# A change to a kernel

A Trainium2 kernel in raw Bass. Each change is traced through the code before it is run; then its result is given, and at the end why.

## The inputs

From the reference program:

~~~python
D_MODEL = 2048
BATCH = 1
SEQ = 256
DEPTH = 1
GLA_HEADS = 4
GLA_KW = D_MODEL // 2
GLA_VW = D_MODEL
GLA_DK = GLA_KW // GLA_HEADS
GLA_DV = GLA_VW // GLA_HEADS
GATE_RANK = 16
GATE_NORM = 16.0
CHUNK = 64
CONV_W = D_MODEL
CONV_K = 3
FFN_HIDDEN = 4 * D_MODEL
EPS = 1e-6
_WIDTHS = (GLA_KW, GLA_KW, GLA_VW, GLA_VW, GATE_RANK, CONV_W, CONV_W, CONV_W, D_MODEL, D_MODEL)
IN_COLS = GLA_KW * 2 + GLA_VW * 2 + GATE_RANK + CONV_W * 3 + D_MODEL * 2
HEAD_DIM = 64
MIX_WIDTH = D_MODEL
N_HEADS_A = (MIX_WIDTH // 2) // HEAD_DIM
N_HEADS_B = (MIX_WIDTH // 2) // HEAD_DIM
WIDTH_A = N_HEADS_A * HEAD_DIM
WIDTH_B = N_HEADS_B * HEAD_DIM
IN_WIDTH = 4 * WIDTH_A + 4 * WIDTH_B
DILATED_CONFIGS = ((128, 1), (512, 4), (2048, 16))
NUM_BUCKETS = 32
T5_MAX_DISTANCE = 1024
GRID_W = 64
NA_ROWS = 8
NA_COLS = 16
NA_COL_BLOCKS = GRID_W // NA_COLS
NA_KEY_COLS = 2 * NA_COLS
DEEPNORM_ALPHA = (2.0 * DEPTH) ** 0.25
DEEPNORM_BETA = (8.0 * DEPTH) ** -0.25
LN_EPS = 1e-5
def setup_inputs(seed=0):
    out = dict(first_inputs(seed))
    for name, value in second_inputs(seed + 1).items():
        if name != "x":
            out[name + "_2"] = value
    return out
def setup_inputs(seed=0):
    import zlib
    import numpy as np
    out = dict(_drawn_inputs(seed))
    spreads = {}
    factors = {'b_gate': 8.0,
     'g_gla_norm': 8.0,
     'g_ffn': 3.442,
     'g_final': 2.777,
     't5_bias_2': 8.0,
     'na_rpb_2': 5.137,
     'ln_bias_2': 2.84}
    for name, (base, spread) in spreads.items():
        noise = np.random.default_rng([zlib.crc32(name.encode()), seed]).standard_normal(out[name].shape)
        drawn = base * np.exp(spread * noise) if base else spread * noise
        out[name] = jnp.asarray(drawn.astype(out[name].dtype))
    for name, factor in factors.items():
        out[name] = (out[name] * factor).astype(out[name].dtype)
    return out
~~~

## The kernel

This version passes the check below. Parts that the changes do not touch are left out, as marked.

~~~python
import numpy as np
import concourse.bass as bass
from concourse import mybir
from contextlib import ExitStack
D = 2048
EPS = 1e-6
LN_EPS = 1e-5
ALPHA = 2.0 ** 0.25
G_MIX, B_GATE, G_GLA, CONV, G_FFN, G_FIN = 0, 16, 24, 28, 76, 92
UNITS = ([("q", j) for j in range(2)] + [("k", j) for j in range(2)] + [("v", j) for j in range(4)]
         + [("ga", j) for j in range(4)] + [("r", j) for j in range(4)] + [("ya", j) for j in range(4)]
         + [(n, j) for j in range(4) for n in ("cc", "cx", "cb")]
         + [("gb", j) for j in range(4)] + [("yb", j) for j in range(4)] + [("wo", j) for j in range(4)]
         + [(n, 4 * q + j) for q in range(4) for n in ("up", "down") for j in range(4)]
         + [(n, g) for g in range(4) for n in ("q2", "k2", "v2")]
         + [("y", g) for g in range(4)] + [("out", j) for j in range(4)])
UI = {key: u for u, key in enumerate(UNITS)}
NS = 4 * len(UNITS)
LATER = {"q": ("turn_qk",), "k": ("turn_qk",), "r": ("turn_r",), "cx": ("turn_cx", "conv0", "conv1"), "cb": ("mul_cb",),
         "yb": ("turn_yb",), "wo": ("turn_wo",), "up": ("turn_up",), "q2": ("none", "turn_qk2"),
         "k2": ("turn_qk2",), "y": ("none", "turn_y")}
LEVELS = (128, 64, 32, 16, 8, 4, 2, 1)
def spans(m):
    if m == 0:
        return [(2, 0, 128)]
    return [(0, 0, 0), (1, 128, 128)]
# ... lines 27 to 96 left out
    if job in ("t5", "lr", "lr_turn", "lr_back"):
# ... lines 98 to 112 left out
def tmp_use(job, a):
    if job == "post" and UNITS[a][0] in ("q", "k", "r", "cc", "cb", "yb", "up", "q2", "k2", "y"):
        return [a]
    if job in ("turn_wo", "turn_x2"):
        return [a]
    return []
SN = {}
TN = {}
def number():
    order = [("vg",)] + [("x", g, b) for g in range(4) for b in range(2)] + [("vr",)]
    tmps = []
    for s in range(NS):
        for job, a in jobs(s):
            order += side_uses(job, a)
            tmps += tmp_use(job, a)
    for n, key in enumerate(order):
        SN[key] = n
    for n, u in enumerate(tmps):
        TN[u] = n
    return tmps
TMPS = number()
def two_block_program(nc, T, C, out):
# ... lines 135 to 137 left out
    ALU = mybir.AluOpType
    ACT = mybir.ActivationFunctionType
    AX = mybir.AxisListType
    ctx = ExitStack()
    with ctx:
        KB = 1024
# ... lines 144 to 150 left out
        def at(name, reg, off, shape, dt=f32):
            return nc.alloc_sbuf_tensor_at(name, shape, dt, offset=region[reg] + off)
        def small(name, shape, dt=f32, bytes_=4):
            n = bytes_
            for s in shape[1:]:
                n *= s
            t = nc.alloc_sbuf_tensor_at(name, shape, dt, offset=misc[0])
            misc[0] += (n + 31) // 32 * 32
            return t
        raw = [at(f"raw{i}", "raw", 8 * KB * i, [128, 4, 512]) for i in range(3)]
        whi = [at(f"whi{i}", "hi", 8 * KB * i, [128, 4, 512], f32r) for i in range(3)]
        wlo = [at(f"wlo{i}", "lo", 8 * KB * i, [128, 4, 512], f32r) for i in range(3)]
        A_hi, A_lo = (at("setA_" + n, "A", o, [128, 16, 256], f32r) for n, o in (("hi", 0), ("lo", 16 * KB)))
        B_hi, B_lo = (at("setB_" + n, "B", o, [128, 16, 256], f32r) for n, o in (("hi", 0), ("lo", 16 * KB)))
        tmp = [at(f"tmp{i}", "tmp", 4 * KB * i, [128, 2, 512]) for i in range(3)]
        X0 = at("X0", "X", 0, [128, 2, D])
        QK = at("QK", "X", 0, [128, 8, 256])
        SC = at("SC", "X", 8 * KB, [128, 3, 4, 128])
        X1 = at("X1", "X", 0, [128, 2, D])
        bia = [at(f"bia{i}", "X", 2 * KB * i, [128, 2, 256]) for i in range(2)]
        Sm = [at(f"Sm{i}", "X", 4 * KB + 2 * KB * i, [128, 2, 256]) for i in range(2)]
        PT = [at(f"PT{i}", "X", 8 * KB + 2 * KB * i, [128, 2, 256], f32r) for i in range(2)]
# ... lines 173 to 177 left out
        RB = at("RB", "X", 4 * KB, [16, 7, 128])
        t5t = at("t5t", "X", 8 * KB, [32, 16])
        VR = at("VR", "Y", 12 * KB + 64, [92, 128])
        VG = at("VG", "Y", 12 * KB + 576, [16, 128])
        GA = at("GA", "Y", 0, [128, 2, D])
        YT = at("YT", "Y", 0, [128, 16, 256])
        V = at("V", "V", 0, [128, 2, D])
        zp = at("zp", "V", 0, [128, 4, 258])
        uu = at("uu", "V", 5 * KB, [128, 4, 256])
        GB = at("GB", "V", 0, [128, 2, D])
# ... lines 188 to 194 left out
        DD = at("DD", "B", 24 * KB, [128, 8, 256])
# ... lines 196 to 212 left out
        VT = small("VT", [128, 108])
# ... lines 214 to 220 left out
        den = [small(f"den{i}", [128, 2]) for i in range(2)]
        rd = [small(f"rd{i}", [128, 2]) for i in range(2)]
# ... lines 223 to 228 left out
        acc = [[ctx.enter_context(nc.psum_tensor(f"acc{i}{t}", [128, 512], f32)) for t in range(2)] for i in range(2)]
        side = [ctx.enter_context(nc.psum_tensor(f"side{i}", [128, 512], f32)) for i in range(4)]
        t5_d = nc.dram_tensor("t5_scratch", [16, 128, 512], f32).ap()
        rb_d = nc.dram_tensor("rb_scratch", [16, 7, 64, 128], f32).ap()
        xs_d = nc.dram_tensor("x_scratch", [256, D], f32).ap()
        def sem(name):
            return ctx.enter_context(nc.semaphore(name))
        s_first = [sem(f"s_first{i}") for i in range(2)]
        s_raw = [sem(f"s_raw{i}") for i in range(3)]
        s_xin = [sem(f"s_xin{i}") for i in range(4)]
        s_id, s_vg, s_vr, s_c = sem("s_id"), sem("s_vg"), sem("s_vr"), sem("s_c")
        s_tab, s_rb, s_rbd, s_t5 = sem("s_tab"), sem("s_rb"), sem("s_rbd"), sem("s_t5")
        s_x1, s_gf, s_xs, s_mk, s_ln = sem("s_x1"), sem("s_gf"), sem("s_xs"), sem("s_mk"), sem("s_ln")
# ... lines 242 to 244 left out
        s_hi, s_lo = sem("s_hi"), sem("s_lo")
        s_mm = sem("s_mm")
        s_ev = [sem(f"s_ev{i}") for i in range(2)]
        s_full = [sem(f"s_full{i}") for i in range(4)]
        s_read = [sem(f"s_read{i}") for i in range(4)]
        s_th = sem("s_th")
        s_lvl, s_one, s_z, s_scz, s_z0 = (sem(n) for n in ("s_lvl", "s_one", "s_z", "s_scz", "s_z0"))
        s_sq = [sem(f"s_sq{i}") for i in range(3)]
        s_ms, s_rt, s_rstd = sem("s_ms"), sem("s_rt"), sem("s_rstd")
        s_wh, s_wl, s_as, s_g1, s_cum = sem("s_wh"), sem("s_wl"), sem("s_as"), sem("s_g1"), sem("s_cum")
# ... lines 255 to 258 left out
        s_mb, s_nm, s_ex = sem("s_mb"), sem("s_nm"), sem("s_ex")
        s_pn, s_ph, s_pl = sem("s_pn"), sem("s_ph"), sem("s_pl")
# ... lines 261 to 263 left out
        s_dv, s_ac, s_po = sem("s_dv"), sem("s_ac"), sem("s_po")
        def full(*key):
            n = SN[key]
            return s_full[n % 4], n // 4 + 1
        def seen(*key):
            n = SN[key]
            return s_read[n % 4], n // 4 + 1
        def mm_done(u):
            return s_mm, 4 * u + 4
        def evacuated(u):
            return s_ev[u % 2], 2 * (u // 2) + 2
        def split_done(s):
            return 4 + s
        def arrived(s):
            return s_raw[s % 3], 16 * (s // 3 + (s % 3 > 0))
        def bias_in(h):
            return s_bia[h % 2], sum(32 if i < 16 else 64 for i in range(h % 2, h + 1, 2))
        def tmp_of(u):
            return tmp[TN[u] % 3]
        def tmp_free(u):
            n = TN[u] - 3
            if n < 0:
                return s_lvl, 1
            kind, j = UNITS[TMPS[n]]
            if kind == "wo":
                return s_sq[1], 2 * j + 2
            if kind == "down":
                return s_sq[2], 2 * (j - 12) + 2
            if kind == "cc":
                return full("turn", TMPS[n] + 1, 1)
            return full("turn", TMPS[n], 1)
        def hi_lo_of(u):
            kind, j = UNITS[u]
            if kind in ("ya", "yb", "up", "q2", "k2", "v2", "y"):
                return B_hi, B_lo
            return A_hi, A_lo
        def ready(u, kk):
            kind, j = UNITS[u]
            part = kk // 2
            if u == 0:
                return seen("x", kk // 4, part % 2)
            if kind == "ya" and j == 0:
                return seen("turn", UI["r", kk // 4], part % 2)
            if kind == "yb" and j == 0:
                return s_cv, part + 1
            if kind == "wo" and j == 0:
                return seen("turn", UI["yb", kk // 4], part % 2)
            if kind == "up" and j == 0:
                return seen("turn", UI["wo", kk // 4], part % 2)
            if kind == "down" and j % 4 == 0:
                return seen("turn", UI["up", j + kk // 4], part % 2)
            if kind == "q2" and j == 0:
                return seen("turn", UI["down", 12 + kk // 4], part % 2)
            if kind == "out" and j == 0:
                return s_yl, part + 1
            return None
# ... lines 320 to 333 left out
        def weights(s):
            kind, j = UNITS[s // 4]
            r0 = 512 * (s % 4)
            c0 = 512 * j
            if kind in ("q", "k", "v", "r", "ga", "gb", "cb", "cc", "cx"):
                w = w_in
                c0 += {"q": 0, "k": 1024, "v": 2048, "r": 4096, "cb": 6160, "cc": 8208, "cx": 10256, "ga": 12304,
                       "gb": 14352}[kind]
            elif kind in ("q2", "k2", "v2", "y"):
                w = w2
                c0 = 512 * (j % 2) + {"q2": 0, "k2": 1024, "v2": 2048, "y": 3072}[kind] + (0 if j < 2 else 4096)
            elif kind == "up":
                w = T["w_ffn_up"][0]
            elif kind == "down":
                w = T["w_ffn_down"][0]
                c0 = 512 * (j % 4)
                r0 += 2048 * (j // 4)
            else:
                w = T[{"ya": "w_gla_out", "yb": "w_conv_out", "wo": "w_o", "out": "w_out_2"}[kind]][0]
            return w[r0:r0 + 512, c0:c0 + 512].rearrange("(k p) n -> p k n", p=128)
        x_v = T["x"].rearrange("a (t p) d -> (a p) t d", p=128)
        o_v = out.rearrange("a (t p) d -> (a p) t d", p=128)
        xs_v = xs_d.rearrange("(t p) d -> p t d", p=128)
        def asf(ap):
            return ap.bitcast(f32)
        def two(ap):
            return ap.rearrange("p (a b) -> p a b", a=2)
        def sync(e):
            def load_x(g):
                e.dma_start(X0[:, :, 512 * g:512 * g + 512], x_v[:, :, 512 * g:512 * g + 512]).then_inc(s_xin[g], 16)
            load_x(0)
            for i in range(2):
                e.dma_start(raw[0][:, 2 * i:2 * i + 2, :], weights(0)[:, 2 * i:2 * i + 2, :]).then_inc(s_first[i], 16)
            load_x(1)
            e.dma_start(raw[1][:, :, :], weights(1)).then_inc(s_raw[1], 16)
            load_x(2)
            e.dma_start(raw[2][:, :, :], weights(2)).then_inc(s_raw[2], 16)
            load_x(3)
            for s in range(NS):
                if s + 3 < NS:
                    e.wait_ge(s_lo, split_done(s))
                    e.dma_start(raw[s % 3][:, :, :], weights(s + 3)).then_inc(s_raw[s % 3], 16)
                if s == 4 * UI["yb", 3] + 3:
                    e.wait_ge(*full("mix", 3, 1))
                    e.wait_ge(s_t5, 128)
                    e.wait_ge(s_rbd, 112)
                    e.dma_start(X1[:, :, :], x_v).then_inc(s_x1, 16)
            for t in range(2):
                for j in (0, 1, 3, 2):
                    if j == 3:
                        e.wait_ge(s_op, t + 1)
                    else:
                        e.wait_ge(s_od, 3 * t + (0, 1, 2).index(j) + 1)
                    e.dma_start(o_v[:, t, 512 * j:512 * j + 512], X2[:, t, 512 * j:512 * j + 512]).then_inc(s_out, 16)
            e.wait_ge(s_out, 128)
            e.wait_ge(s_xs, 32)
            e.wait_ge(s_t5, 128)
            e.wait_ge(s_rbd, 112)
        def pool(e):
            po = 0
            e.dma_start(VG[:, :], T["g_mix"].rearrange("o (r c) -> (o r) c", c=128)).then_inc(s_vg, 16)
            e.wait_ge(s_xin[2], 16)
            row = 0
            for name in ("b_gate", "g_gla_norm", "conv_w", "g_ffn", "g_final"):
# ... lines 398 to 406 left out
                row += n
            e.dma_start(tmp[2][:, :, :], C["lvl"].rearrange("p (a m) t -> p a (m t)", a=2)).then_inc(s_c, 16)
            e.dma_start(wlr[:, :, :], w_in[:, 6144:6160].rearrange("(k p) n -> p k n", p=128)).then_inc(s_c, 16)
            e.dma_start(wgu[:, :], T["w_gate_up"][0]).then_inc(s_c, 16)
            e.wait_ge(s_c, 48)
            e.tensor_copy(lvl[:, :, :], tmp[2][:, :, :].rearrange("p a (m t) -> p (a m) t", t=128)).then_inc(s_lvl, 1)
            e.memset(ones[:, :], 1.0).then_inc(s_one, 1)
            def fetch_bias(h):
# ... lines 415 to 508 left out
        def scalar(e):
# ... lines 510 to 512 left out
            n = SN["vg",]
            e.activation(VT[:, 0:16], side[n % 4][:, 0:16], ACT.Copy).then_inc(s_read[n % 4], 1)
            e.wait_ge(*seen("vg"))
            def split(s):
                r = s % 3
                if s == 0:
                    for k in range(4):
                        e.wait_ge(s_first[k // 2], 16)
                        e.activation(whi[0][:, k, :], raw[0][:, k, :], ACT.Copy).then_inc(s_hi, 1)
                    return
                e.wait_ge(*arrived(s))
                if s >= 3:
                    e.wait_ge(s_mm, s - 2)
                e.activation(whi[r][:, :, :], raw[r][:, :, :], ACT.Copy).then_inc(s_hi, 1)
            def hi_of(key, dst, b):
                n = SN[key]
                e.wait_ge(*full(*key))
                e.activation(dst[:, 2 * b:2 * b + 2, :], two(side[n % 4][:, :]), ACT.Copy).then_inc(s_th, 1)
            def hi_scaled(key, dst, col, b):
                n = SN[key]
                e.wait_ge(*full(*key))
                for j in range(2):
                    g = VT[:, col + 2 * b + j:col + 2 * b + j + 1]
                    h = e.activation(dst[:, 2 * b + j, :], side[n % 4][:, 256 * j:256 * j + 256], ACT.Copy, scale=g)
                h.then_inc(s_th, 1)
            def turn_x(g):
                for b in range(2):
                    hi_scaled(("x", g, b), A_hi[:, 4 * g:4 * g + 4, :], G_MIX + 4 * g, b)
            def copies(u, dst, scale):
                for b in range(2):
                    n = SN["turn", u, b]
                    e.wait_ge(*full("turn", u, b))
                    e.activation(dst[:, 2 * b:2 * b + 2, :], two(side[n % 4][:, :]), ACT.Copy,
                                 scale=scale).then_inc(s_read[n % 4], 1)
            def squares(u, i, j):
                tm = tmp_of(u)
                e.wait_ge(*evacuated(u))
                e.wait_ge(*tmp_free(u))
                for t in range(2):
                    e.activation(tm[:, t, :], X1[:, t, 512 * j:512 * j + 512], ACT.Square,
                                 accum_out=ssq[i][:, t, j:j + 1]).then_inc(s_sq[i], 1)
            def root(n):
                e.wait_ge(s_ms, n + 1)
                e.activation(sst[n][:, :], sst[n][:, :], ACT.Sqrt).then_inc(s_rt, 1)
            def post(u):
# ... lines 558 to 562 left out
                if kind in ("q", "k", "cc", "cb", "q2", "k2"):
                    rs = rstd[2] if kind in ("q2", "k2") else rstd[0]
                    e.wait_ge(s_rstd, 3 if kind in ("q2", "k2") else 1)
                    e.wait_ge(*tmp_free(u))
                    e.activation(tmp_of(u)[:, 0, :], a0[:, :], ACT.Copy, scale=rs[:, 0:1]).then_inc(ev, 1)
                elif kind == "v":
                    e.wait_ge(s_rstd, 1)
                    e.activation(V[:, 0, 512 * j:512 * j + 512], a0[:, :], ACT.Copy, scale=rstd[0][:, 0:1]).then_inc(ev, 1)
                elif kind in ("ga", "gb"):
                    if kind == "gb":
# ... lines 573 to 594 left out
                                     scale=rstd[2][:, t:t + 1]).then_inc(s_vh, 1)
                elif kind == "out" and j == 2:
                    e.activation(lrs[:, :], sst[2][:, :], ACT.Sqrt).then_inc(s_ac, 1)
            turn_x(0)
            split(0)
            for s in range(NS):
                if s == 0:
                    turn_x(1)
                    split(1)
                    turn_x(2)
                if s + 2 < NS:
                    split(s + 2)
                if s == 1:
                    turn_x(3)
                    n = SN["vr",]
                    e.wait_ge(*full("vr"))
                    e.activation(VT[:, 16:108], side[n % 4][:, 0:92], ACT.Copy).then_inc(s_read[n % 4], 1)
                    e.wait_ge(*seen("vr"))
                for job, a in jobs(s):
                    if job == "square":
                        for g in range(4):
                            e.wait_ge(s_xin[g], 16)
                        for h in range(2):
                            if a == 1:
# ... lines 619 to 623 left out
                    elif job == "t5":
                        n = SN["t5",]
                        e.wait_ge(*full("t5"))
                        e.activation(t5v[:, :], side[n % 4][0:16, :], ACT.Copy).then_inc(s_read[n % 4], 1)
                    elif job == "lr_split":
                        e.wait_ge(s_c, 48)
                        e.activation(wlr_hi[:, :, :], wlr[:, :, :], ACT.Copy).then_inc(s_wh, 1)
                    elif job in ("lr", "lr_back"):
                        n = SN[job,]
                        e.wait_ge(*full(job))
                        e.activation(lrT[:, :], side[n % 4][0:16, 0:256], ACT.Copy).then_inc(s_read[n % 4], 1)
                    elif job == "lr_turn":
                        n = SN[job,]
# ... lines 637 to 725 left out
                    elif job == "att":
                        if a % 2 and a >= 3:
# ... lines 728 to 730 left out
                            e.activation(YT[0:64, p, :], side[n % 4][0:64, 0:256], ACT.Copy)
                            e.activation(YT[64:128, p, :], side[n % 4][0:64, 256:512], ACT.Copy).then_inc(s_read[n % 4], 1)
                        for h in ((a - 2, a - 1) if a >= 2 and a % 2 == 0 else ()):
                            n = SN["probs", h]
                            e.wait_ge(*full("probs", h))
                            if h >= 2:
                                e.wait_ge(*full("values", h // 2 - 1))
                            e.activation(PT[h % 2][:, :, :], two(side[n % 4][:, :]), ACT.Copy).then_inc(s_ph, 1)
                        for h in ((a, a + 1) if a < 32 and a % 2 == 0 else ()):
                            b = h % 2
                            e.wait_ge(s_nm, h + 1)
                            for t in range(2):
                                e.activation(Sm[b][:, t, :], Sm[b][:, t, :], ACT.Exp, bias=nmx[b][:, t:t + 1],
                                             accum_out=den[b][:, t:t + 1]).then_inc(s_ex, 1)
                    elif job == "post":
                        post(a)
# ... lines 747 to 753 left out
        def vector(e):
            dv = 0
            th = 0
            e.wait_ge(*seen("vg"))
            def split(s):
                r = s % 3
                if s == 0:
                    for k in range(4):
                        e.wait_ge(s_hi, k + 1)
                        e.tensor_tensor(wlo[0][:, k, :], raw[0][:, k, :], asf(whi[0][:, k, :]),
                                        ALU.subtract).then_inc(s_lo, 1)
                    return
                e.wait_ge(s_hi, split_done(s))
                e.tensor_tensor(wlo[r][:, :, :], raw[r][:, :, :], asf(whi[r][:, :, :]), ALU.subtract).then_inc(s_lo, 1)
            def lo_of(key, lo, hi, b):
                nonlocal th
                n = SN[key]
                th += 1
                e.wait_ge(s_th, th)
                e.tensor_tensor(lo[:, 2 * b:2 * b + 2, :], two(side[n % 4][:, :]), asf(hi[:, 2 * b:2 * b + 2, :]),
                                ALU.subtract).then_inc(s_read[n % 4], 1)
            def lo_scaled(key, lo, hi, col, b):
                nonlocal th
                n = SN[key]
                th += 1
                e.wait_ge(s_th, th)
                for j in range(2):
                    g = VT[:, col + 2 * b + j:col + 2 * b + j + 1]
                    d = e.scalar_tensor_tensor(out=lo[:, 2 * b + j, :], in0=side[n % 4][:, 256 * j:256 * j + 256], scalar=g,
                                               in1=asf(hi[:, 2 * b + j, :]), op0=ALU.mult, op1=ALU.subtract)
                d.then_inc(s_read[n % 4], 1)
            def turn_x(g):
                for b in range(2):
                    lo_scaled(("x", g, b), A_lo[:, 4 * g:4 * g + 4, :], A_hi[:, 4 * g:4 * g + 4, :], G_MIX + 4 * g, b)
            def rms(n):
                nonlocal dv
                count = (2, 4, 4)[n]
                e.wait_ge(s_sq[n], 2 * count)
                e.tensor_reduce(sst[n][:, :], ssq[n][:, :, 0:count], AX.X, ALU.add).then_inc(s_dv, 1)
                dv += 1
                e.wait_ge(s_dv, dv)
                e.tensor_scalar(sst[n][:, :], sst[n][:, :], 1.0 / D, EPS, ALU.mult, ALU.add).then_inc(s_ms, 1)
                e.wait_ge(s_rt, n + 1)
                e.reciprocal(rstd[n][:, :], sst[n][:, :]).then_inc(s_rstd, 1)
            def land(m):
                for i, (o, ss, t0) in enumerate(spans(m)):
                    n = SN["gram", m, i]
                    ps = side[n % 4][:, :].rearrange("p (h t) -> p h t", h=4)
                    e.wait_ge(*full("gram", m, i))
                    e.wait_ge(s_scz, 1)
                    if m == 0:
                        e.tensor_copy(SC[:, o, :, :], ps).then_inc(s_read[n % 4], 1)
                    else:
                        mk = lvl[:, 7 if m < 0 else m - 1, :].unsqueeze(1).to_broadcast([128, 4, 128])
                        e.wait_ge(s_lvl, 1)
                        e.copy_predicated(SC[:, o, :, :], mk, ps).then_inc(s_read[n % 4], 1)
# ... lines 810 to 824 left out
            def post(u):
# ... lines 826 to 865 left out
                elif kind in ("wo", "down"):
                    if kind == "wo":
                        e.wait_ge(s_x1, 16)
                    for t in range(2):
                        xv = X1[:, t, 512 * (j % 4):512 * (j % 4) + 512]
                        e.tensor_tensor(xv, acc[u % 2][t][:, :], xv, ALU.add).then_inc(ev, 1)
                elif kind == "up":
                    e.wait_ge(s_rstd, 2)
                    e.wait_ge(*tmp_free(u))
                    e.tensor_scalar(tmp_of(u)[:, 1, :], a1[:, :], rstd[1][:, 1:2], 0.0, ALU.mult, ALU.max).then_inc(ev, 1)
                elif kind == "v2":
                    if j == 3:
                        e.wait_ge(*full("scores", 23))
                    for t in range(2):
                        e.wait_ge(s_vh, 2 * j + t + 1)
                        e.scalar_tensor_tensor(out=vlo[j][:, t, :], in0=acc[u % 2][t][:, :], scalar=rstd[2][:, t:t + 1],
                                               in1=asf(vhi[j][:, t, :]), op0=ALU.mult, op1=ALU.subtract).then_inc(ev, 1)
                elif kind == "out":
                    e.wait_ge(s_x2[j], 16)
                    for t in range(2):
# ... lines 886 to 890 left out
                        e.wait_ge(ev, 2 * (u // 2) + t + 1)
                        e.bn_stats(bst[:, t, j, :], xv).then_inc(s_dv, 1)
                        dv += 1
                        if j == 3:
                            e.wait_ge(s_dv, dv)
                            e.bn_aggr(mv[:, t, :], bst[:, t, :, :].rearrange("p a b -> p (a b)")).then_inc(s_dv, 1)
                            dv += 1
                            finish(t)
            def finish(t):
                v, r, m = lvar[:, t:t + 1], lrs[:, t:t + 1], nmu[:, t:t + 1]
                e.wait_ge(s_dv, dv)
                e.tensor_scalar(v, mv[:, t, 1:2], LN_EPS, None, ALU.add).then_inc(s_var, 1)
                e.wait_ge(s_sd, t + 1)
                e.reciprocal(r, v).then_inc(s_rs, 1)
                e.wait_ge(s_rs, t + 1)
                e.scalar_tensor_tensor(out=m, in0=mv[:, t, 0:1], scalar=-1.0, in1=r, op0=ALU.mult,
                                       op1=ALU.mult).then_inc(s_nmu, 1)
                e.wait_ge(s_ln, 32)
                for j in range(3):
                    xv = X2[:, t, 512 * j:512 * j + 512]
                    gn, bi = lngB[:, 512 * j:512 * j + 512], lnbB[:, 512 * j:512 * j + 512]
                    last_stage(xv, gn, bi, t, r)
            def last_stage(xv, gn, bi, t, r):
                nonlocal dv
                e.scalar_tensor_tensor(out=xv, in0=xv, scalar=mv[:, t, 0:1], in1=gn, op0=ALU.subtract,
                                       op1=ALU.mult).then_inc(s_dv, 1)
                dv += 1
                e.wait_ge(s_dv, dv)
                e.scalar_tensor_tensor(out=xv, in0=xv, scalar=r, in1=bi, op0=ALU.mult, op1=ALU.add).then_inc(s_od, 1)
            turn_x(0)
            split(0)
            for s in range(NS):
                if s == 0:
                    turn_x(1)
                    split(1)
                    turn_x(2)
                if s + 2 < NS:
                    split(s + 2)
                if s == 1:
                    turn_x(3)
                    e.wait_ge(*seen("vr"))
                for job, a in jobs(s):
                    if job == "rms":
                        rms(a)
                    elif job == "lr_split":
                        e.wait_ge(s_wh, 1)
                        e.tensor_tensor(wlr_lo[:, :, :], wlr[:, :, :], asf(wlr_hi[:, :, :]), ALU.subtract).then_inc(s_wl, 1)
                    elif job == "gate":
                        for b in range(4):
# ... lines 940 to 946 left out
                    elif job == "logsig":
                        e.wait_ge(s_as, 1)
                        e.scalar_tensor_tensor(out=QK[:, :, :], in0=DD[:, :, :], scalar=0.0, in1=QK[:, :, :], op0=ALU.min,
                                               op1=ALU.subtract).then_inc(s_g1, 1)
                    elif job == "scan":
                        e.wait_ge(s_g1, 1)
# ... lines 953 to 1035 left out
                    elif job == "att":
                        for h in ((a - 2, a - 1) if a >= 2 and a % 2 == 0 else ()):
# ... lines 1038 to 1041 left out
                            e.wait_ge(s_ph, h + 1)
                            e.tensor_tensor(PTl[h // 8][b][:, :, :], two(side[n % 4][:, :]), asf(PT[b][:, :, :]),
                                            ALU.subtract).then_inc(s_read[n % 4], 1)
                        for h in ((a - 1, a) if a < 32 and a % 2 else ()):
                            b = h % 2
                            e.wait_ge(s_ex, 2 * h + 2)
                            e.reciprocal(rd[b][:, :], den[b][:, :]).then_inc(s_dv, 1)
                            dv += 1
                            e.wait_ge(s_dv, dv)
                            for t in range(2):
                                d = e.tensor_scalar(Sm[b][:, t, :], Sm[b][:, t, :], rd[b][:, t:t + 1], None, ALU.mult)
                            d.then_inc(s_pn, 1)
                        for h in ((a, a + 1) if a < 32 and a % 2 == 0 else ()):
                            b = h % 2
                            n = SN["scores", h]
# ... lines 1057 to 1065 left out
                            e.wait_ge(*seen("scores", h))
                            e.tensor_reduce(mx[b][:, :], Sm[b][:, :, :], AX.X, ALU.max).then_inc(s_dv, 1)
                            dv += 1
                            e.wait_ge(s_dv, dv)
                            e.tensor_scalar(nmx[b][:, :], mx[b][:, :], -1.0, None, ALU.mult).then_inc(s_nm, 1)
                    elif job == "post":
                        post(a)
        def tensor(e):
            def take(key):
                n = SN[key]
                if n >= 4:
                    e.wait_ge(s_read[n % 4], n // 4)
                return side[n % 4], s_full[n % 4]
            def vectors(key, src, n):
                bank, done = take(key)
                e.transpose(bank[:, 0:n], src[:, :], ident[0:n, 0:n]).then_inc(done, 1)
            def products(s, tiles=(0, 1), ks=range(4)):
                u, c, r = s // 4, s % 4, s % 3
                hi, lo = hi_lo_of(u)
                if c == 0 and ks[0] == 0 and u >= 2:
                    e.wait_ge(*evacuated(u - 2))
                for k in ks:
                    kk = 4 * c + k
                    if kk % 2 == 0 and ready(u, kk):
                        e.wait_ge(*ready(u, kk))
                    if s == 0:
                        e.wait_ge(s_lo, k + 1)
                    elif k == ks[0]:
                        e.wait_ge(s_lo, split_done(s))
                    for t in tiles:
                        o = acc[u % 2][t][:, :]
                        xh, xl = hi[:, kk, 128 * t:128 * t + 128], lo[:, kk, 128 * t:128 * t + 128]
                        e.matmul(o, xl, whi[r][:, k, :], start=kk == 0, stop=False)
                        e.matmul(o, xh, wlo[r][:, k, :], start=False, stop=False)
                        f = e.matmul(o, xh, whi[r][:, k, :], start=False, stop=kk == 15)
                if k == 3 and (s < NS - 3 or s == NS - 1):
                    f.then_inc(s_mm, 1)
            def turn(key, b, src):
                bank, done = take(key)
                for j in range(2):
                    for t in range(2):
                        f = e.transpose(bank[:, 256 * j + 128 * t:256 * j + 128 * t + 128], src(t, 2 * b + j), ident[:, :])
                f.then_inc(done, 1)
            def turn_x(g):
                e.wait_ge(s_xin[g], 16)
                for b in range(2):
                    turn(("x", g, b), b, lambda t, j: X0[:, t, 512 * g + 128 * j:512 * g + 128 * j + 128])
            def gram(m):
                if m < 0:
                    for n in range(2):
                        for j in range(2):
                            for b in range(2):
                                e.wait_ge(*seen("turn", UI["qk"[n], j], b))
                    lh, rh = kT, qT
                else:
                    e.wait_ge(s_kq, 2 * m + 2)
                    lh = rh = QK
                for i, (o, ss, t0) in enumerate(spans(m)):
                    bank, done = take(("gram", m, i))
                    for h in range(4):
                        for dd in range(2):
                            j = 2 * h + dd
                            f = e.matmul(bank[:, 128 * h:128 * h + 128], lh[:, j, ss:ss + 128], rh[:, j, t0:t0 + 128],
                                         start=dd == 0, stop=dd == 1)
                    f.then_inc(done, 1)
            def mix(h):
                vh = slice(512 * h, 512 * h + 512)
                if h == 0:
                    for i in range(2):
                        e.wait_ge(*seen("gram", 7, i))
                    for j in range(4):
                        e.wait_ge(*evacuated(UI["v", j]))
                bank, done = take(("mix", h, 0))
                e.matmul(bank[:, :], SC[:, 0, h, :], V[:, 0, vh], start=True, stop=True).then_inc(done, 1)
                bank, done = take(("mix", h, 1))
                e.matmul(bank[:, :], SC[:, 2, h, :], V[:, 0, vh], start=True, stop=False)
                e.matmul(bank[:, :], SC[:, 1, h, :], V[:, 1, vh], start=False, stop=True).then_inc(done, 1)
# ... lines 1143 to 1161 left out
            def probs(h):
                b = h % 2
                e.wait_ge(s_pn, h + 1)
                bank, done = take(("probs", h))
                for s in range(2):
                    for t in range(2):
                        f = e.transpose(bank[:, 256 * s + 128 * t:256 * s + 128 * t + 128],
                                        Sm[b][:, t, 128 * s:128 * s + 128], ident[:, :])
                f.then_inc(done, 1)
# ... lines 1171 to 1181 left out
                                         x[:, s, 128 * j + 64 * i:128 * j + 64 * i + 64],
                                         y[i][:, s, :], start=s == 0 and n == 0, stop=s == 1 and n == 2)
                f.then_inc(done, 1)
            e.wait_ge(s_id, 16)
            e.wait_ge(s_vg, 16)
            vectors(("vg",), VG, 16)
            turn_x(0)
            for s in range(NS):
                if s == 0:
                    products(0, ks=(0,))
                    turn_x(1)
                    products(0, ks=(1, 2))
                    turn_x(2)
                    products(0, ks=(3,))
                elif s == 1:
                    products(1, ks=(0,))
                    turn_x(3)
                    products(1, ks=(1, 2, 3))
                    e.wait_ge(s_vr, 80)
                    vectors(("vr",), VR, 92)
                elif s < NS - 3:
# ... lines 1203 to 1207 left out
                for job, a in jobs(s):
                    if job == "t5":
                        bank, done = take(("t5",))
                        e.wait_ge(s_tab, 32)
                        e.matmul(bank[0:16, :], t5t[:, :], oneh[:, :], start=True, stop=True).then_inc(done, 1)
                    elif job == "lr":
                        e.wait_ge(s_wl, 1)
# ... lines 1215 to 1303 left out
_INS = ["x", "g_mix", "w_in", "w_gate_up", "b_gate", "g_gla_norm", "w_gla_out", "conv_w", "w_conv_out", "w_o", "g_ffn",
        "w_ffn_up", "w_ffn_down", "g_final", "w_in_2", "w_out_2", "t5_bias_2", "na_rpb_2", "ln_gain_2", "ln_bias_2"]
def kernel(**inputs):
# ... lines 1307 to 1311 left out
    arrays, T, C = {}, {}, {}
    for name in _INS:
        a = _np.ascontiguousarray(inputs[name])
        arrays[f"in_{name}"] = a
        T[name] = nc.dram_tensor(f"in_{name}", a.shape, _mybir.dt.from_np(a.dtype), kind="ExternalInput").ap()
    for name, a in shape_constants().items():
        arrays[f"const_{name}"] = a
        C[name] = nc.dram_tensor(f"const_{name}", a.shape, _mybir.dt.from_np(a.dtype), kind="ExternalInput").ap()
    out = nc.dram_tensor("out", (1, 256, 2048), _mybir.dt.float32, kind="ExternalOutput").ap()
# ... lines 1321 to 1324 left out
~~~

## The check

Each version is built for the chip and then run in the instruction-level simulator with its race detector on. The run must end, and the outputs must be finite and agree with the reference within bounds. A version can fail by a data race, a semaphore race, a deadlock, NaN or inf, wrong values, a read of memory that it has not written, or a refusal by the build. The simulator fills memory that was never written with NaN and refuses most reads of bytes that still belong to an earlier tile. The race detector takes semaphore waits and drains, with what follows from them, as order. Queue order serves between TensorE's matmuls and transposes, except in the row-tile case below; on another engine it does not order a compute instruction's write after an earlier compute instruction's read, whatever the distance. It also counts as data races, when nothing orders them, two engines on one PSUM bank and 32-partition quadrant, reads included; two matmuls from different row tiles of one tiling mode into one bank and quadrant; and two Pool instructions in which different Q7 cores both read or both write the same 16 partitions, the cores being counted from each operand's start partition. A wait on an engine's compute instruction covers its earlier compute instructions. Most reads of SBUF or PSUM bytes last written under another tensor's name are refused, padding included.

## Change 1, to the kernel above

~~~diff
--- before.py
+++ after.py
@@ -233,9 +233,9 @@
         xs_d = nc.dram_tensor("x_scratch", [256, D], f32).ap()
         def sem(name):
             return ctx.enter_context(nc.semaphore(name))
-        s_first = [sem(f"s_first{i}") for i in range(2)]
+        s_first = [[sem(f"s_first{s}{i}") for i in range(2)] for s in range(2)]
         s_raw = [sem(f"s_raw{i}") for i in range(3)]
-        s_xin = [sem(f"s_xin{i}") for i in range(4)]
+        s_xa, s_xin = sem("s_xa"), [sem(f"s_xin{i}") for i in range(4)]
         s_id, s_vg, s_vr, s_c = sem("s_id"), sem("s_vg"), sem("s_vr"), sem("s_c")
         s_tab, s_rb, s_rbd, s_t5 = sem("s_tab"), sem("s_rb"), sem("s_rbd"), sem("s_t5")
         s_x1, s_gf, s_xs, s_mk, s_ln = sem("s_x1"), sem("s_gf"), sem("s_xs"), sem("s_mk"), sem("s_ln")
@@ -248,6 +248,7 @@
         s_full = [sem(f"s_full{i}") for i in range(4)]
         s_read = [sem(f"s_read{i}") for i in range(4)]
         s_th = sem("s_th")
+        s_zero = sem("s_zero")
         s_lvl, s_one, s_z, s_scz, s_z0 = (sem(n) for n in ("s_lvl", "s_one", "s_z", "s_scz", "s_z0"))
         s_sq = [sem(f"s_sq{i}") for i in range(3)]
         s_ms, s_rt, s_rstd = sem("s_ms"), sem("s_rt"), sem("s_rstd")
@@ -273,9 +274,9 @@
         def evacuated(u):
             return s_ev[u % 2], 2 * (u // 2) + 2
         def split_done(s):
-            return 4 + s
+            return 7 + s if s > 0 else 4
         def arrived(s):
-            return s_raw[s % 3], 16 * (s // 3 + (s % 3 > 0))
+            return s_raw[s % 3], 16 * (s // 3 + (s % 3 > 1))
         def bias_in(h):
             return s_bia[h % 2], sum(32 if i < 16 else 64 for i in range(h % 2, h + 1, 2))
         def tmp_of(u):
@@ -361,11 +362,16 @@
         def sync(e):
             def load_x(g):
                 e.dma_start(X0[:, :, 512 * g:512 * g + 512], x_v[:, :, 512 * g:512 * g + 512]).then_inc(s_xin[g], 16)
-            load_x(0)
-            for i in range(2):
-                e.dma_start(raw[0][:, 2 * i:2 * i + 2, :], weights(0)[:, 2 * i:2 * i + 2, :]).then_inc(s_first[i], 16)
+            def load_half(s, i):
+                e.dma_start(raw[s][:, 2 * i:2 * i + 2, :], weights(s)[:, 2 * i:2 * i + 2, :]).then_inc(s_first[s][i], 16)
+            e.dma_start(VG[:, :], T["g_mix"].rearrange("o (r c) -> (o r) c", c=128)).then_inc(s_vg, 16)
+            e.dma_start(X0[:, :, 0:256], x_v[:, :, 0:256]).then_inc(s_xa, 16)
+            load_half(0, 0)
+            e.dma_start(X0[:, :, 256:512], x_v[:, :, 256:512]).then_inc(s_xin[0], 16)
+            load_half(0, 1)
             load_x(1)
-            e.dma_start(raw[1][:, :, :], weights(1)).then_inc(s_raw[1], 16)
+            load_half(1, 0)
+            load_half(1, 1)
             load_x(2)
             e.dma_start(raw[2][:, :, :], weights(2)).then_inc(s_raw[2], 16)
             load_x(3)
@@ -391,7 +397,6 @@
             e.wait_ge(s_rbd, 112)
         def pool(e):
             po = 0
-            e.dma_start(VG[:, :], T["g_mix"].rearrange("o (r c) -> (o r) c", c=128)).then_inc(s_vg, 16)
             e.wait_ge(s_xin[2], 16)
             row = 0
             for name in ("b_gate", "g_gla_norm", "conv_w", "g_ffn", "g_final"):
@@ -515,11 +520,6 @@
             e.wait_ge(*seen("vg"))
             def split(s):
                 r = s % 3
-                if s == 0:
-                    for k in range(4):
-                        e.wait_ge(s_first[k // 2], 16)
-                        e.activation(whi[0][:, k, :], raw[0][:, k, :], ACT.Copy).then_inc(s_hi, 1)
-                    return
                 e.wait_ge(*arrived(s))
                 if s >= 3:
                     e.wait_ge(s_mm, s - 2)
@@ -535,8 +535,11 @@
                     g = VT[:, col + 2 * b + j:col + 2 * b + j + 1]
                     h = e.activation(dst[:, 2 * b + j, :], side[n % 4][:, 256 * j:256 * j + 256], ACT.Copy, scale=g)
                 h.then_inc(s_th, 1)
-            def turn_x(g):
-                for b in range(2):
+            def split_part(s, k):
+                e.wait_ge(s_first[s][k // 2], 16)
+                e.activation(whi[s][:, k, :], raw[s][:, k, :], ACT.Copy).then_inc(s_hi, 1)
+            def turn_x(g, parts=(0, 1)):
+                for b in parts:
                     hi_scaled(("x", g, b), A_hi[:, 4 * g:4 * g + 4, :], G_MIX + 4 * g, b)
             def copies(u, dst, scale):
                 for b in range(2):
@@ -595,23 +598,27 @@
                                      scale=rstd[2][:, t:t + 1]).then_inc(s_vh, 1)
                 elif kind == "out" and j == 2:
                     e.activation(lrs[:, :], sst[2][:, :], ACT.Sqrt).then_inc(s_ac, 1)
-            turn_x(0)
-            split(0)
+            turn_x(0, (0,))
+            split_part(0, 0)
+            turn_x(0, (1,))
+            for k in range(1, 4):
+                split_part(0, k)
+            turn_x(1)
+            for k in range(4):
+                split_part(1, k)
             for s in range(NS):
-                if s == 0:
-                    turn_x(1)
-                    split(1)
-                    turn_x(2)
                 if s + 2 < NS:
                     split(s + 2)
-                if s == 1:
-                    turn_x(3)
+                if s < 2:
+                    turn_x(s + 2)
+                if s == 2:
                     n = SN["vr",]
                     e.wait_ge(*full("vr"))
                     e.activation(VT[:, 16:108], side[n % 4][:, 0:92], ACT.Copy).then_inc(s_read[n % 4], 1)
                     e.wait_ge(*seen("vr"))
                 for job, a in jobs(s):
                     if job == "square":
+                        e.wait_ge(s_xa, 16)
                         for g in range(4):
                             e.wait_ge(s_xin[g], 16)
                         for h in range(2):
@@ -754,15 +761,10 @@
         def vector(e):
             dv = 0
             th = 0
+            e.memset(tmp[0][:, 0, :], 0.0).then_inc(s_zero, 1)
             e.wait_ge(*seen("vg"))
             def split(s):
                 r = s % 3
-                if s == 0:
-                    for k in range(4):
-                        e.wait_ge(s_hi, k + 1)
-                        e.tensor_tensor(wlo[0][:, k, :], raw[0][:, k, :], asf(whi[0][:, k, :]),
-                                        ALU.subtract).then_inc(s_lo, 1)
-                    return
                 e.wait_ge(s_hi, split_done(s))
                 e.tensor_tensor(wlo[r][:, :, :], raw[r][:, :, :], asf(whi[r][:, :, :]), ALU.subtract).then_inc(s_lo, 1)
             def lo_of(key, lo, hi, b):
@@ -782,8 +784,11 @@
                     d = e.scalar_tensor_tensor(out=lo[:, 2 * b + j, :], in0=side[n % 4][:, 256 * j:256 * j + 256], scalar=g,
                                                in1=asf(hi[:, 2 * b + j, :]), op0=ALU.mult, op1=ALU.subtract)
                 d.then_inc(s_read[n % 4], 1)
-            def turn_x(g):
-                for b in range(2):
+            def split_part(s, k):
+                e.wait_ge(s_hi, 4 * s + k + 1)
+                e.tensor_tensor(wlo[s][:, k, :], raw[s][:, k, :], asf(whi[s][:, k, :]), ALU.subtract).then_inc(s_lo, 1)
+            def turn_x(g, parts=(0, 1)):
+                for b in parts:
                     lo_scaled(("x", g, b), A_lo[:, 4 * g:4 * g + 4, :], A_hi[:, 4 * g:4 * g + 4, :], G_MIX + 4 * g, b)
             def rms(n):
                 nonlocal dv
@@ -896,6 +901,16 @@
                             e.bn_aggr(mv[:, t, :], bst[:, t, :, :].rearrange("p a b -> p (a b)")).then_inc(s_dv, 1)
                             dv += 1
                             finish(t)
+            def divide(h):
+                nonlocal dv
+                b = h % 2
+                e.wait_ge(s_ex, 2 * h + 2)
+                e.reciprocal(rd[b][:, :], den[b][:, :]).then_inc(s_dv, 1)
+                dv += 1
+                e.wait_ge(s_dv, dv)
+                for t in range(2):
+                    d = e.tensor_scalar(Sm[b][:, t, :], Sm[b][:, t, :], rd[b][:, t:t + 1], None, ALU.mult)
+                d.then_inc(s_pn, 1)
             def finish(t):
                 v, r, m = lvar[:, t:t + 1], lrs[:, t:t + 1], nmu[:, t:t + 1]
                 e.wait_ge(s_dv, dv)
@@ -917,17 +932,24 @@
                 dv += 1
                 e.wait_ge(s_dv, dv)
                 e.scalar_tensor_tensor(out=xv, in0=xv, scalar=r, in1=bi, op0=ALU.mult, op1=ALU.add).then_inc(s_od, 1)
-            turn_x(0)
-            split(0)
+            turn_x(0, (0,))
+            split_part(0, 0)
+            turn_x(0, (1,))
+            for k in range(1, 4):
+                split_part(0, k)
+            turn_x(1)
+            for k in range(4):
+                split_part(1, k)
             for s in range(NS):
-                if s == 0:
-                    turn_x(1)
-                    split(1)
-                    turn_x(2)
+                for job, a in jobs(s):
+                    if job == "att" and a < 32 and a % 2:
+                        divide(a - 1)
+                        divide(a)
                 if s + 2 < NS:
                     split(s + 2)
-                if s == 1:
-                    turn_x(3)
+                if s < 2:
+                    turn_x(s + 2)
+                if s == 2:
                     e.wait_ge(*seen("vr"))
                 for job, a in jobs(s):
                     if job == "rms":
@@ -1042,15 +1064,6 @@
                             e.wait_ge(s_ph, h + 1)
                             e.tensor_tensor(PTl[h // 8][b][:, :, :], two(side[n % 4][:, :]), asf(PT[b][:, :, :]),
                                             ALU.subtract).then_inc(s_read[n % 4], 1)
-                        for h in ((a - 1, a) if a < 32 and a % 2 else ()):
-                            b = h % 2
-                            e.wait_ge(s_ex, 2 * h + 2)
-                            e.reciprocal(rd[b][:, :], den[b][:, :]).then_inc(s_dv, 1)
-                            dv += 1
-                            e.wait_ge(s_dv, dv)
-                            for t in range(2):
-                                d = e.tensor_scalar(Sm[b][:, t, :], Sm[b][:, t, :], rd[b][:, t:t + 1], None, ALU.mult)
-                            d.then_inc(s_pn, 1)
                         for h in ((a, a + 1) if a < 32 and a % 2 == 0 else ()):
                             b = h % 2
                             n = SN["scores", h]
@@ -1088,8 +1101,8 @@
                     kk = 4 * c + k
                     if kk % 2 == 0 and ready(u, kk):
                         e.wait_ge(*ready(u, kk))
-                    if s == 0:
-                        e.wait_ge(s_lo, k + 1)
+                    if s < 2:
+                        e.wait_ge(s_lo, 4 * s + k + 1)
                     elif k == ks[0]:
                         e.wait_ge(s_lo, split_done(s))
                     for t in tiles:
@@ -1106,9 +1119,15 @@
                     for t in range(2):
                         f = e.transpose(bank[:, 256 * j + 128 * t:256 * j + 128 * t + 128], src(t, 2 * b + j), ident[:, :])
                 f.then_inc(done, 1)
+            def zeros(n):
+                for i in range(n):
+                    e.matmul(acc[1][0][:, 0:256], tmp[0][:, 0, 0:128], tmp[0][:, 0, 0:256], start=True, stop=True)
             def turn_x(g):
-                e.wait_ge(s_xin[g], 16)
                 for b in range(2):
+                    if g > 0 or b > 0:
+                        e.wait_ge(s_xin[g], 16)
+                    else:
+                        e.wait_ge(s_xa, 16)
                     turn(("x", g, b), b, lambda t, j: X0[:, t, 512 * g + 128 * j:512 * g + 128 * j + 128])
             def gram(m):
                 if m < 0:
@@ -1182,21 +1201,26 @@
                                          x[:, s, 128 * j + 64 * i:128 * j + 64 * i + 64],
                                          y[i][:, s, :], start=s == 0 and n == 0, stop=s == 1 and n == 2)
                 f.then_inc(done, 1)
+            e.wait_ge(s_zero, 1)
+            zeros(2)
             e.wait_ge(s_id, 16)
             e.wait_ge(s_vg, 16)
             vectors(("vg",), VG, 16)
             turn_x(0)
+            zeros(2)
             for s in range(NS):
                 if s == 0:
-                    products(0, ks=(0,))
+                    products(0, ks=(0, 1))
                     turn_x(1)
-                    products(0, ks=(1, 2))
+                    products(0, ks=(2, 3))
+                elif s == 1:
+                    products(1, ks=(0, 1))
                     turn_x(2)
-                    products(0, ks=(3,))
-                elif s == 1:
-                    products(1, ks=(0,))
+                    products(1, ks=(2, 3))
+                elif s == 2:
+                    products(2, ks=(0,))
                     turn_x(3)
-                    products(1, ks=(1, 2, 3))
+                    products(2, ks=(1, 2, 3))
                     e.wait_ge(s_vr, 80)
                     vectors(("vr",), VR, 92)
                 elif s < NS - 3:
~~~

### Trace

1. The hunks, in order.
   - Semaphores: `s_first` becomes two pairs; `s_xa` and `s_zero` are new.
   - `split_done`, `arrived`: new counts.
   - sync: loads `VG`, splits X0's first block (columns 0:256, 256:512), and loads raw[0] and raw[1] as halves.
   - pool: loses the `VG` load.
   - scalar: `split_part` for s = 0 and 1, a new prologue, turn_x(2) and turn_x(3) in trips 0 and 1, `vr` in trip 2, and an `s_xa` wait before the squares.
   - vector: memset of tmp[0], the same reordering, and `divide` moved to the head of the trip.
   - tensor: per-k `s_lo` waits for s < 2, `zeros` into acc[1][0], split x waits, new interleaving, `vr` in trip 2.

2. Split counts. Scalar gives `s_hi` 4 increments for s=0 and 4 for s=1, then one per split. After split(2) it stands at 9, and `split_done(2)` = 9; split(3) gives 10 = 7+3; the last gives 7+(NS-1). `split_done(0)` = 4 and `split_done(1)` = 8 also match. Vector gives `s_lo` the same counts in the same order. The per-k wait `4 * s + k + 1` is 1..4 and 5..8, the exact part. Each counter has one incrementing engine, so no foreign increment can meet these waits.

3. Raw arrivals. weights(0) and weights(1) now use only `s_first`. s=2 waits s_raw[2] for 16*(0+1)=16, its first load. s=3 waits s_raw[0] for 16, and weights(3) is the first load there. s=4 waits s_raw[1] for 16, weights(4). s=5 waits 32. A middle slice, s=100 (100%3=1), waits 16*33=528; loads 4, 7, ..., 100 number 33. All agree. Each half has its own semaphore, so the full 16 means its data has landed, as the Trainium skill's DMA page requires of a wait.

4. Could sync overwrite raw[0] or raw[1] early? weights(3) goes out after `s_lo` 4 and weights(4) after 8. Every subtract of that slice is then done, and each followed its scalar copy through `s_hi`. The reload is ordered after both readers.

5. X0's first block. Tensor's turn(("x",0,0)) reads columns 0..255 after `s_xa` 16; b=1 reads 256..511 after s_xin[0]. Other groups wait s_xin[g]. The squares read all of X0 and now also wait `s_xa`. Pool's wait on s_xin[2] concerns another load.

6. `VG` moves from the pool queue to sync. Its bytes lie at Y 12 KB+576, directly after VR's 512 bytes at 12 KB+64, so pool's VR loads do not touch them. Tensor still waits s_vg 16 before the transpose.

7. Side numbering: vg 0, x00..x31 1..8, vr 9. On tensor, x10 (3) needs no take wait, x11 (4) waits s_read[0]≥1, x20 (5) s_read[1]≥1, x21 (6) s_read[2]≥1, x30 (7) s_read[3]≥1, x31 (8) s_read[0]≥2, vr (9) s_read[1]≥2. The readers keep the order x00 to x31 on scalar and vector, so `s_th` 1..8 pair off.

8. Do the new prologues deadlock?
   - Tensor: x00, x01, products(0) k=0,1, x10, x11, k=2,3, products(1) k=0,1, x20, x21, k=2,3, products(2) k=0, x30, x31, k=1..3, vr.
   - products(0) k=0,1 need s_lo 2 and seen x00; vector reaches them after x01, which tensor has already issued.
   - Scalar's turn_x(1) then needs x10, reached after s_lo 2. k=2,3 need s_lo 4, before turn_x(1) on vector.
   - products(1) kk=4 needs seen x10 and s_lo 5; both precede trip 0's end without needing x20.
   - Scalar trip 0: split(2) needs only a DMA issued at the start, then x20. Trip 1: split(3) needs s_mm 1 and weights(3), which needs s_lo 4; then x30, which needs s_lo 9 from vector's trip 0.
   - Trip 2: split(4) needs s_mm 2, and vr follows products(2).
   
   No cycle in this stretch.

9. Does moving vr to trip 2 cross a job in trip 0 or 1? `jobs` and `side_uses` are left out. The printed lines show that `t5` uses t5t, at X 8 KB, inside X0, so it belongs after X0 has been consumed. Nothing printed puts a side user or a gate job in trips 0 or 1; this stays unproved.

10. `zeros`. Vector memsets tmp[0][:, 0, :], 512 fp32, under the name tmp0; tensor waits s_zero 1 before reading columns 0:128 and 0:256. Both operands are fp32 in SBUF and the 256-column output fits one bank. acc[1][0] is next used by unit 1, whose kk=0 matmul has start=True, so the zeros do not remain. Both calls precede products(0), and all writers of the bank up to then are TensorE with full tiles.

11. Who next writes tmp[0]? TMPS[0] is q unit 0, whose a0 evacuation fills it; the wait at the head of `post` is in the left-out lines. Even without that wait, scalar and vector have passed full x10 or its consequence, issued by tensor after both `zeros`. TensorE matmuls complete in program order by the Trainium skill's tensor page, and a wait covers earlier instructions. Pool's printed use is tmp[2] only.

12. WAR on whi/wlo. split(3) waits s_mm 1, increased on products(0)'s last matmul: ks=(2,3) ends with k=3, so the increment is still issued, likewise for products(1) and (2). Vector's wlo write waits `s_hi`, which follows that wait.

13. `divide` at the trip's head. It runs for odd a, heads a-1 and a, on s_ex 2h+2. Those exps need s_nm from vector's even att a-1. If one trip held both att jobs, vector would stop on itself; `jobs` is left out. Can the printed code bound it? UNITS leaves 64 trips from q2 0 to the last y, and about 35 att jobs; v2 3 waits scores 23, given in att 22. One job per trip fits, but this is not a proof.

14. With att a-1 in the previous trip, could scalar's exp there depend on vector's split(s+2)? Scalar in trip s-1 needs products(s-2) for split(s+1), whose `s_lo` count came in vector's trip s-4. Tensor's products up to s+1 already have their splits. No cycle shows.

15. Hazards of the moved block: odd att did no other printed vector work. rd[b]'s earlier reads are ordered before the new reciprocal by the even job's s_ph wait (s_pn, transpose, PT copy, s_ph). `dv` is nonlocal and follows program order. The s_ex wait moves along, so none is lost.

16. Four semaphores are added net (s_first two, s_xa, s_zero); the Trainium skill gives 256 per core, and the printed names are well below that.

17. Weighing. The printed counts, waits and operands close. The riskiest access is the early tmp[0]/acc[1][0] use, closed by `e.wait_ge(s_zero, 1)` and the tensor-issued x10 transposes. The residual risk is job placement in steps 9 and 13, which would give a deadlock. The forecast is a pass.

Verdict before the run: it passes the check (chance of passing: 86 in 100).

### Result

The version passed the check. It also gave the right result on a Trainium2 chip.

## Why change 1 passed

A near version failed with a data race:

~~~text
RaceCondition: Single-core race (core 0)
READ(tmp0_62) without proper synchronization with prior op WRITE(tmp0_62) which is DVE instruction #1, but this READ is only synchronized with DVE instructions through #0.
Prior Instruction I-3522 : DVE Memset out=[dt.float32@tmp0_62_set:[[1024, 128], [1, 512]]] mode=Const constant=0  update:S[s_zero]++1
Current Instruction I-5753 :  PE Matmult out=[dt.float32@acc10_set:[[512, 128], [1, 256]]] in=[dt.float32@tmp0_62_set:[[1024, 128], [1, 256]], dt.float32@tmp0_62_set:[[1024, 128], [1, 128]]] start_tensor_calc=True stop_tensor_calc=True tile_size=(128, 128) tile_position=(0, 0) 
~~~

From that version to this one:

~~~diff
--- before.py
+++ after.py
@@ -1202,4 +1202,6 @@
                                          y[i][:, s, :], start=s == 0 and n == 0, stop=s == 1 and n == 2)
                 f.then_inc(done, 1)
+            e.wait_ge(s_zero, 1)
+            zeros(2)
             e.wait_ge(s_id, 16)
             e.wait_ge(s_vg, 16)
~~~

The fragile new access is `zeros`, TensorE reading `tmp[0][:, 0, ...]` that VectorE fills with `e.memset(tmp[0][:, 0, :], 0.0).then_inc(s_zero, 1)`. The engines run independently, so only a semaphore orders the read after the write. The passing version has `e.wait_ge(s_zero, 1)` before the first `zeros(2)`; it covers the second call too, since TensorE waits in program order.

The near version lacks that wait and the first `zeros(2)`, but keeps the one after `turn_x(0)`. Before it TensorE waits only on DMA semaphores, `s_id`, `s_vg`, `s_xa` and `s_xin[0]`. `take` waits for nothing, because `vg` and the two transposes have numbers 0, 1 and 2, below 4. So no VectorE instruction is covered. The message says this: I-5753, a Matmult into `acc10` reading `tmp0_62` 256 and 128 wide, follows I-3522, the Memset, "only synchronized with DVE instructions through #0". The rule comes from the message and the Trainium skill's account of independent engines.

The other end also holds: the scalar and vector prologues both pass x10, a transpose TensorE issues after both calls, before either engine could refill `tmp[0]`. `start=kk == 0` in unit 1 overwrites what `zeros` left in `acc[1][0]`.

The trace in hindsight. The forecast was right. Step 10 decided it, naming the `s_zero` wait between the memset and the matmuls, the very line missing from the near version; step 11 closed the later refill of `tmp[0]`. Steps 9 and 13 rested on the left-out `jobs` and `side_uses`, and "about 35 att jobs" was a guess; step 11 left the head of `post` unseen. The pass settles, for the checker, that moving `vr` to trip 2 and `divide` to the head of the trip causes no deadlock or race; the chip's right result supports the same run there.

To carry over. When a change adds matmuls that read a buffer another engine has just filled, check that the reading queue itself waits, before its first such read, on that fill, on a later compute instruction of the engine that filled it, or on something ordered after it through other waits or drains; waits on DMA semaphores for other buffers, whose DMAs were not issued behind such a wait or drain, do not cover it.
